# A change to a kernel

A Trainium2 kernel in Tile for eight cores. Each change is traced through the code before it is run; then its result is given, and at the end why.

## The inputs

From the reference program:

~~~python
D_MODEL = 1024
BATCH = 1
SEQ = 512
DEPTH = 1
ATTN_HEADS = 8
KV_HEADS = 2
HEAD_DIM = 64
Q_PER_KV = ATTN_HEADS // KV_HEADS
ATTN_WIDTH = ATTN_HEADS * HEAD_DIM
KV_WIDTH = KV_HEADS * HEAD_DIM
SSM_WIDTH = D_MODEL - ATTN_WIDTH
SSM_GROUP = 16
SSM_GROUPS = SSM_WIDTH // SSM_GROUP
SSM_STATE = 64
CMP_BLOCK = 32
CMP_STRIDE = 16
CMP_HIDDEN = 256
SEL_BLOCK = 64
SEL_TOPN = 16
WINDOW = 512
Q_BLOCK = 128
FORCE_SCORE = 1.0e4
ROPE_THETA = 10000.0
FFN_DIM = 2816
CONV_WIDTH = 3
NORM_EPS = 1e-6
IN_WIDTH = ATTN_WIDTH + 6 * KV_WIDTH + 3 * ATTN_HEADS + SSM_WIDTH
kernel_name = "hymba_nsa_s5_convffn_layer"
_first_inputs = setup_float32
_narrow_inputs = setup_float32
~~~

The reference program's inputs, by name, type and shape, before any split over the cores:

~~~text
x: bfloat16 [1, 512, 1024]
c: bfloat16 [1, 1024]
norm1_g: bfloat16 [1, 1024]
norm2_g: bfloat16 [1, 1024]
normf_g: bfloat16 [1024]
w_ada: bfloat16 [1, 1024, 6144]
b_ada: bfloat16 [1, 6144]
w_in: bfloat16 [1, 1024, 1816]
pe_k: bfloat16 [1, 32, 64]
pe_v: bfloat16 [1, 32, 64]
w_ck1: bfloat16 [1, 2048, 256]
w_ck2: bfloat16 [1, 256, 64]
w_cv1: bfloat16 [1, 2048, 256]
w_cv2: bfloat16 [1, 256, 64]
lam_re: bfloat16 [1, 32, 64]
lam_im: bfloat16 [1, 32, 64]
log_step: bfloat16 [1, 32]
b_re: bfloat16 [1, 32, 64, 16]
b_im: bfloat16 [1, 32, 64, 16]
c_re: bfloat16 [1, 32, 16, 64]
c_im: bfloat16 [1, 32, 16, 64]
d_skip: bfloat16 [1, 32, 16]
w_glu: bfloat16 [1, 512, 512]
b_glu: bfloat16 [1, 512]
attn_norm_g: bfloat16 [1, 512]
ssm_norm_g: bfloat16 [1, 512]
w_o: bfloat16 [1, 1024, 1024]
w_up: bfloat16 [1, 1024, 5632]
conv_w: bfloat16 [1, 3, 5632]
conv_b: bfloat16 [1, 5632]
w_down: bfloat16 [1, 2816, 1024]
~~~

## The kernel

This version passes the check below. Parts that the changes do not touch are left out, as marked.

~~~python
import math
import numpy as np
import ml_dtypes
import concourse.bass as bass
from concourse import mybir
from concourse.kernels.custom_comms.mesh import tile_mesh_allgather_device, tile_mesh_alltoall_device
BF = mybir.dt.bfloat16
F32 = mybir.dt.float32
HF = mybir.dt.float16
I32 = mybir.dt.int32
AF = mybir.ActivationFunctionType
ALU = mybir.AluOpType
AX = mybir.AxisListType
G8 = [list(range(8))]
EPS = 1e-6
NEG = -1.0e30
F = 2816
FS = 352
MULTS = list(range(9)) + list(range(7, -1, -1)) + [8 * (k + 1) for k in range(64)]
NM = len(MULTS)
MESH = ("core_a", "core_b", "hbm")
GC = 0.7978845608028654
def input_shard_spec():
    return {
        "lam_re": (None, MESH, None),
        "lam_im": (None, MESH, None),
        "log_step": (None, MESH),
        "b_re": (None, MESH, None, None),
        "b_im": (None, MESH, None, None),
        "c_re": (None, MESH, None, None),
        "c_im": (None, MESH, None, None),
        "d_skip": (None, MESH, None),
        "w_down": (None, MESH, None),
    }
def _const_a():
    ident = np.eye(128)
# ... lines 37 to 47 left out
    return np.concatenate([ident, rm, mask, cm.reshape(128, 128), np.tile(np.eye(64), (2, 2)), np.tile(rm[:64, :64], (2, 2))], 1)
def _const_b():
    half = 32
    inv = np.power(10000.0, -np.arange(half) * 2.0 / 64)
    ang = np.arange(512)[None, :] * inv[:, None]
    return np.concatenate([np.tile(np.cos(ang), (4, 1)), np.tile(np.sin(ang), (4, 1))], 1)
def kernel(tc, ins, outs):
    nc = tc.nc
    class Ordered:
        def __init__(self, eng):
            self.eng = eng
        def __getattr__(self, name):
            fn = getattr(self.eng, name)
            def call(*args, **kw):
                r = fn(*args, **kw)
                if hasattr(r, "ins"):
                    tc.keep_in_program_order(r)
                return r
            return call
    V = Ordered(nc.vector)
    A = Ordered(nc.scalar)
    T = Ordered(nc.tensor)
    G = Ordered(nc.gpsimd)
# ... lines 71 to 73 left out
    mu_d = nc.inline_tensor(np.tile(np.array(MULTS, np.float32), (128, 1)), name="const_m")
    with tc.sbuf_pool(name="sb", bufs=1) as sb, tc.sbuf_pool(name="wk", bufs=2) as wk, \
            tc.psum_pool(name="ps", bufs=6) as pp, tc.psum_pool(name="pq", bufs=2) as pq, nc.allow_non_contiguous_dma(reason="small vectors"), \
            nc.allow_low_precision(reason="16-bit operands"):
        def psum(name, dt=F32, pool=None):
            return (pool or pp).tile([128, 512 if dt is F32 else 1024], dt, name=name, tag="ps" if pool is None else "pq")
        pid = nc.sync.partition_id()
        kvj = pid // 4
        S = Ordered(nc.sync)
        def load(shape, src, name, eng=None, dt=BF, **kw):
            t = sb.tile(shape, dt, name=name, **kw)
            (eng or S).dma_start(out=t[:], in_=src)
            return t
        A.preload_act_table(AF.Exp)
        ca = load([128, 768], ca_d[:], "ca", A)
        ident, rm, maskd, cmask = ca[:, 0:128], ca[:, 128:256], ca[:, 256:384], ca[:, 384:512]
# ... lines 90 to 94 left out
        xt = sb.tile([128, 4, 1024], BF, name="xt", tag="t8b")
# ... lines 96 to 98 left out
        r1 = sb.tile([72, 128], BF, name="r1")
        S.dma_start(out=r1[0:8, :], in_=ins["norm1_g"][0].rearrange("(a b) -> a b", b=128))
        S.dma_start(out=r1[8:56, :], in_=ins["b_ada"][0].rearrange("(a b) -> a b", b=128))
        r2 = sb.tile([64, 128], BF, name="r2")
        Bt = sb.tile([128, 2, 2, 16], BF, name="Bt")
        lsr = sb.tile([2, 2], BF, name="lsr")
        dsk = sb.tile([128, 1], BF, name="dsk")
        G.dma_start(out=lsr[:], in_=ins["log_step"][0].rearrange("(a b) -> a b", b=2))
        lam4 = sb.tile([4, 128], BF, name="lam4")
# ... lines 108 to 117 left out
        epsc = sb.tile([128, 1], F32, name="epsc")
        V.memset(epsc[:], EPS)
        ones = sb.tile([128, 128], BF, name="ones")
        V.memset(ones[:], 1.0)
        bpad = sb.tile([128, 2, 2, 240], BF, name="bpad")
        V.memset(bpad[:], 0.0)
        se = sb.tile([128, 4, 240], BF, name="se")
        st = sb.tile([128, 8, 112], BF, name="st")
        V.memset(se[64:128], 0.0)
        V.memset(st[:], 0.0)
        Sp = sb.tile([128, 2, 2, 64], BF, name="Sp")
        V.memset(Sp[:], 0.0)
        r3 = sb.tile([8, 384], BF, name="r3")
        V.memset(r3[:], 0.0)
        vsb = sb.tile([128, 4, 2, 65], BF, name="vsb")
        V.memset(vsb[:, :, :, 64:65], 1.0)
        vcm = sb.tile([31, 65], HF, name="vcm")
        V.memset(vcm[:, 64:65], 1.0)
        dmy = sb.tile([128, 8], F32, name="dmy")
        ident16 = sb.tile([128, 128], HF, name="ident16")
        def rsq(out, in_, scale, nm):
            A.activation(out, in_, AF.Abs_reciprocal_sqrt, scale=scale, bias=epsc[0:out.shape[0], 0:1])
        def tr_rows(src, nrow, name):
            p_ = psum("p" + name, BF)
            T.transpose(p_[:, 0:nrow], src, ident[0:nrow, 0:nrow])
            t = sb.tile([128, nrow], F32, name=name)
            A.copy(t[:], p_[:, 0:nrow])
            return t
        cs = sb.tile([128, 8], HF, name="cs")
        ce = sb.tile([128, 8], F32, name="ce")
# ... lines 148 to 154 left out
        def ada(w, ncol, name):
            p_ = psum("pa" + name)
            for i in range(ncol):
                for k in range(8):
                    T.matmul(p_[:, i:i + 1], lhsT=w[:, k, 128 * i:128 * i + 128], rhs=cs[:, k:k + 1],
                             start=(k == 0), stop=(k == 7))
            mine = sb.tile([128, ncol], F32, name="mine" + name)
            V.tensor_copy(mine[:], p_[:, 0:ncol])
            return mine
        def ag(mine, ncol, name):
            every = sb.tile([128, 8, ncol], F32, name="every" + name)
            tile_mesh_allgather_device(tc, every[:], mine[:], "R p f -> S p R f", replica_groups=G8)
            return every
        wm = psum("wm", pool=pq)
        def warm(n, ap, w=None):
            for i in range(n):
                T.matmul((w or wm)[:], lhsT=ap[:, 0:128], rhs=ap, start=True, stop=True)
        lsw = sb.tile([2, 128], BF, name="lsw")
        step = sb.tile([128, 2], F32, name="step")
        lam = sb.tile([128, 4], F32, name="lam")
        lr, li = lam[:, 0:2], lam[:, 2:4]
        mlth = sb.tile([128, 2, 2], F32, name="mlth")
        mag = sb.tile([128, 2, 17], F32, name="mag")
        ang = sb.tile([128, 2, 2, NM], F32, name="ang")
        rnd = sb.tile([128, 2 * 2 * NM], F32, name="rnd")
        angf = ang[:].rearrange("p a b c -> p (a b c)")
        MAGIC = 12582912.0
        ss = sb.tile([128, 2, 4], F32, name="ss")
        xsq = sb.tile([128, 1024], BF, name="xsq")
        win = sb.tile([128, 8, 516], BF, name="win")
        def xstat(m):
            A.activation(xsq[:, 0:512], xt[:, m, 0:512], AF.Square, accum_out=ss[:, 0, m:m + 1])
            V.scalar_tensor_tensor(xsq[:, 512:1024], xt[:, m, 512:1024], 1.0, xt[:, m, 512:1024], op0=ALU.mult, op1=ALU.mult,
                                   accum_out=ss[:, 1, m:m + 1])
# ... lines 189 to 195 left out
        def ldwin(lst):
            for off, src, n in lst:
                S.dma_start(out=win[:, :, off:off + n], in_=wv[:, :, bass.ds(src, n)])
# ... lines 199 to 203 left out
        r4 = sb.tile([32, 128], BF, name="r4")
        S.dma_start(out=r4[:, 0:64], in_=ins["pe_k"][0])
        S.dma_start(out=r4[:, 64:128], in_=ins["pe_v"][0])
        w1c = sb.tile([128, 32, 256], BF, name="w1c", tag="t16")
        S.dma_start(out=w1c[0:64], in_=ins["w_ck1"][0].rearrange("(i d) h -> d i h", d=64))
        S.dma_start(out=w1c[64:128], in_=ins["w_cv1"][0].rearrange("(i d) h -> d i h", d=64))
        wck2 = load([128, 2, 64], ins["w_ck2"][0].rearrange("(a p) d -> p a d", p=128), "wck2")
        wcv2 = load([128, 2, 64], ins["w_cv2"][0].rearrange("(a p) d -> p a d", p=128), "wcv2")
        wa2 = load([128, 8, 512], wav[:, :, bass.ds(pid * 512 + 2048, 512)], "wa2")
        S.dma_start(out=r1[56:64, :], in_=ins["norm2_g"][0].rearrange("(a b) -> a b", b=128))
        S.dma_start(out=r1[64:72, :], in_=ins["normf_g"].rearrange("(a b) -> a b", b=128))
        wg = load([128, 4, 512], ins["w_glu"][0].rearrange("(p g) n -> p g n", g=4), "wg")
        mixv = sb.tile([128, 3, 4], BF, name="mixv")
        S.dma_start(out=mixv[:, 0], in_=ins["attn_norm_g"][0].rearrange("(p g) -> p g", g=4))
        S.dma_start(out=mixv[:, 1], in_=ins["ssm_norm_g"][0].rearrange("(p g) -> p g", g=4))
        S.dma_start(out=mixv[:, 2], in_=ins["b_glu"][0].rearrange("(p g) -> p g", g=4))
        xo = load([64, 1024], ins["x"][0][bass.ds(pid * 64, 64), :], "xo")
        wos = load([128, 4, 1024], ins["w_o"][0][512:1024].rearrange("(p g) n -> p g n", g=4), "wos")
        woa = sb.tile([128, 4, 1024], BF, name="woa")
        wdn = sb.tile([128, 3, 1024], BF, name="wdn")
        wup = sb.tile([128, 8, 2 * FS], BF, name="wup")
# ... lines 225 to 245 left out
        rr = sb.tile([128, 4], F32, name="rr")
# ... lines 247 to 251 left out
        dr = sb.tile([128, 4, 128], HF, name="dr")
# ... lines 253 to 255 left out
        n1g, bada = c1[:, 0:8], c1[:, 8:56]
        A.activation(angf, angf, AF.Sin, scale=6.283184)
        mod1 = sb.tile([128, 16], F32, name="mod1")
        V.tensor_add(mod1[:], ev1[:].rearrange("p a b -> p (a b)"), bada[:, 0:16])
        sh1 = mod1[:, 0:8]
        G1 = sb.tile([128, 8], F32, name="G1")
        V.scalar_tensor_tensor(G1[:], mod1[:, 8:16], 1.0, n1g, op0=ALU.add, op1=ALU.mult)
        hT = sb.tile([128, 8, 512], HF, name="hT", tag="t8a")
        pA = psum("pA", pool=pq)
        def zk(p, i, k):
            T.matmul(p[:], lhsT=win[:, k, i * 128:i * 128 + 128], rhs=hT[:, k], start=(k == 0), stop=(k == 7))
        def hx(dt):
            p_ = psum("pxt")
            for m in range(4):
                T.matmul(p_[:, m * 128:m * 128 + 128], lhsT=xt[:, m, dt * 128:dt * 128 + 128], rhs=dr[:, m], start=True, stop=True)
            if dt % 2 == 0:
                V.tensor_scalar(hT[:, dt], p_[:], G1[:, dt:dt + 1], sh1[:, dt:dt + 1], op0=ALU.mult, op1=ALU.add)
            else:
                A.activation(hT[:, dt], p_[:], AF.Identity, scale=G1[:, dt:dt + 1], bias=sh1[:, dt:dt + 1])
# ... lines 275 to 279 left out
        dsf = sb.tile([128, 1], F32, name="dsf")
        V.tensor_copy(dsf[64:128], dsk[64:128])
        dsd = sb.tile([128, 64], BF, name="dsd")
# ... lines 283 to 285 left out
        E = G
        sn, co = ang[:, 0], ang[:, 1]
        Pre = sb.tile([128, 2, 17], F32, name="Pre")
        Pim = sb.tile([128, 2, 17], F32, name="Pim")
        E.tensor_mul(Pre[:], mag[:], co[:, :, 0:17])
        E.tensor_mul(Pim[:], mag[:], sn[:, :, 0:17])
        def small(name, shape=(128, 2)):
            return sb.tile(list(shape), F32, name=name)
# ... lines 294 to 307 left out
        def b3(ap, n):
            return ap.unsqueeze(2).to_broadcast([128, 2, n])
        Bre, Bim = Bt[:, 0], Bt[:, 1]
        bb = sb.tile([128, 2, 2, 16], F32, name="bb")
        tb = sb.tile([128, 2, 16], F32, name="tb")
        tb2 = sb.tile([128, 2, 16], F32, name="tb2")
# ... lines 314 to 320 left out
        def outer(eng, o, ar, ai, br, bi, n, kind, nm):
            x0 = wk.tile([128, 2, n, 16], F32, name="x0" + nm, tag="ox0")
            x1 = wk.tile([128, 2, n, 16], F32, name="x1" + nm, tag="ox1")
            def pb(ap):
                return ap.unsqueeze(3).to_broadcast([128, 2, n, 16])
            def cbc(ap):
                return ap.unsqueeze(2).to_broadcast([128, 2, n, 16])
# ... lines 328 to 337 left out
        Vm = sb.tile([128, 2, 2, 144], BF, name="Vm")
        Wt = sb.tile([128, 2, 2, 128], BF, name="Wt")
        outer(E, Wt[:, 0].rearrange("p a b -> p (a b)"), Pre[:, :, 9:17], Pim[:, :, 9:17], bb[:, 0], bb[:, 1], 8, "re", "c")
        outer(V, Wt[:, 1].rearrange("p a b -> p (a b)"), Pre[:, :, 9:17], Pim[:, :, 9:17], bb[:, 0], bb[:, 1], 8, "im", "d")
        zA = sb.tile([64, 512], HF, name="zA")
        uT = sb.tile([128, 512], BF, name="uT")
        zB = sb.tile([128, 512], HF, name="zB")
        zC = sb.tile([64, 512], HF, name="zC")
        C2 = sb.tile([128, 512], HF, name="C2")
        qr = sb.tile([128, 512], HF, name="qr")
        kr = sb.tile([128, 512], HF, name="kr")
        def rope_mul(z, n, nm):
            a_ = wk.tile([128, 512], HF, name="ra" + nm, tag="ra")
            b_ = wk.tile([128, 512], HF, name="rb" + nm, tag="rb")
            V.tensor_mul(b_[0:n], z[:], sinT[0:n])
            V.tensor_mul(a_[0:n], z[:], cosT[0:n])
            return a_, b_
        def rope_mm(ab, n, w0, w1, dst, m, nm):
            p_ = psum("prot" + nm)
            T.matmul(p_[0:m], lhsT=w1, rhs=ab[1][0:n], start=True, stop=False)
            T.matmul(p_[0:m], lhsT=w0, rhs=ab[0][0:n], start=False, stop=True)
            A.copy(dst, p_[0:m])
# ... lines 360 to 372 left out
        U = sb.tile([128, 4, 64], BF, name="U")
        V.tensor_copy(U[:].rearrange("p a b -> p (a b)"), pU[:, 0:256])
        rope_mm(abq, 64, eye2[0:64], rot2[0:64], qr[:], 128, "q")
        p_ = psum("pwt", BF)
# ... lines 377 to 379 left out
        Ws = sb.tile([128, 2, 2, 128], BF, name="Ws")
# ... lines 381 to 387 left out
        p_ = psum("ppe", BF)
        T.transpose(p_[:, 0:32], r4[:], ident[0:32, 0:32])
        peT = sb.tile([128, 32], HF, name="peT")
# ... lines 391 to 399 left out
        outer(V, Vm[:, 1].rearrange("p a b -> p (a b)"), Pre[:, :, 0:9], Pim[:, :, 0:9], Cre, Cim, 9, "nim", "b")
        rope_mm(abk, 128, ident, rm, kr[:], 128, "k")
        In = sb.tile([128, 2, 2, 64], F32, name="In")
        V.tensor_copy(In[:].rearrange("p a b c -> p (a b c)"), pI[:, 0:256])
        ck, sk = co[:, :, 17:81], sn[:, :, 17:81]
        za = sb.tile([128, 2, 2, 64], F32, name="za")
        zt = sb.tile([128, 2, 64], F32, name="zt")
        zt2 = sb.tile([128, 2, 64], F32, name="zt2")
# ... lines 408 to 413 left out
        zs = sb.tile([128, 2, 2, 64], F32, name="zs")
        for ri in range(2):
            for gp in range(2):
                V.tensor_tensor_scan(zs[:, ri, gp], mag[:, gp, 8:9].to_broadcast([128, 64]), za[:, ri, gp], 0.0, op0=ALU.mult, op1=ALU.add)
        V.tensor_mul(za[:, 0], zs[:, 0], ck)
        V.tensor_mul(zt[:], zs[:, 1], sk)
        V.tensor_sub(Sp[:, 0, :, 1:64], za[:, 0, :, 0:63], zt[:, :, 0:63])
        G.tensor_mul(za[:, 1], zs[:, 1], ck)
        G.tensor_mul(zt2[:], zs[:, 0], sk)
        G.tensor_add(Sp[:, 1, :, 1:64], za[:, 1, :, 0:63], zt2[:, :, 0:63])
        toep = sb.tile([128, 4, 128], BF, name="toep")
        pTs = [psum("pT0"), psum("pT1")]
        for g in range(4):
            gp, g2 = g // 2, g % 2
            h = slice(64 * g2, 64 * g2 + 64)
            for tau in range(8):
                for ri in range(2):
                    T.matmul(pTs[g2][:, gp * 128 + 16 * tau:gp * 128 + 128], lhsT=bpad[h, ri, gp, 112 - 16 * tau:240 - 16 * tau],
                             rhs=Vm[h, ri, gp, 0:128 - 16 * tau], start=(tau == 0 and ri == 0), stop=(tau == 7 and ri == 1),
                             skip_group_check=True)
        for g2 in range(2):
            A.copy(toep[:, g2:4:2], pTs[g2][:, 0:256].rearrange("p (a b) -> p a b", a=2))
        f01 = sb.tile([128, 2, 512], HF, name="f01")
        for e in range(2):
            V.tensor_tensor(out=f01[:, e].rearrange("p (n i) -> p n i", i=16), in0=C2[:].rearrange("p (n i) -> p n i", i=16),
                            in1=peT[:, 16 * e:16 * e + 16].unsqueeze(1).to_broadcast([128, 32, 16]), op=ALU.add)
        gat = sb.tile([128, 4, 3], F32, name="gat")
        for m in range(4):
            p_ = psum("pD")
            for k in range(8):
                T.matmul(p_[:, 0:131], lhsT=hT[:, k, m * 128:m * 128 + 128], rhs=win[:, k, 384:515], start=(k == 0), stop=(k == 7))
            A.copy(vsb[:, m, :, 0:64], p_[:, 0:128].rearrange("p (a b) -> p a b", a=2))
            V.tensor_scalar(gat[:, m], p_[:, 128:131], -1.0, 80.0, op0=ALU.mult, op1=ALU.min)
        mine2 = ada(wa2, 4, "2")
        ev2 = ag(mine2, 4, "2")
        pYs = [psum("pY0"), psum("pY1")]
        for g in range(4):
            gp, g2 = g // 2, g % 2
            h = slice(64 * g2, 64 * g2 + 64)
            o_ = pYs[g2][:, gp * 64:gp * 64 + 64]
            T.matmul(o_, lhsT=toep[:, g], rhs=U[:, g], start=True, stop=False)
            T.matmul(o_, lhsT=Vm[h, 0, gp, 16:144], rhs=Sp[h, 0, gp], start=False, stop=False)
            T.matmul(o_, lhsT=Vm[h, 1, gp, 16:144], rhs=Sp[h, 1, gp], start=False, stop=True)
        Yc = sb.tile([128, 4, 64], BF, name="Yc")
        for g2 in range(2):
            A.copy(Yc[:, g2:4:2], pYs[g2][:, 0:128].rearrange("p (a b) -> p a b", a=2))
        A.activation(dmy[:, 5:6], Yc[:, 0, 0:1], AF.Gelu_apprx_tanh)
        nmx = sb.tile([128, 2, 4], F32, name="nmx")
        dgn = sb.tile([128, 2, 512], BF, name="dgn")
        def smax(m):
            n = (m + 1) * 128
            ps2 = []
            for b in range(2):
                p_ = psum("pS")
                h = slice(64 * b, 64 * b + 64)
                T.matmul(p_[:, 0:n], lhsT=qr[h, m * 128:n], rhs=kr[h, 0:n], start=True, stop=False, skip_group_check=True)
                ps2.append(p_)
            for b in range(2):
                p_ = ps2[b]
                T.matmul(p_[:, m * 128:n], lhsT=ident, rhs=maskd, start=False, stop=True, skip_group_check=True)
            for b in range(2):
                V.tensor_reduce(nmx[:, b, m:m + 1], ps2[b][:, 0:n], axis=AX.X, op=ALU.max, negate=True)
            V.tensor_scalar(dgn[:, 0, m * 128:n], ident, nmx[:, 0, m:m + 1], None, op0=ALU.mult)
            A.activation(dgn[:, 1, m * 128:n], ident, AF.Copy, scale=nmx[:, 1, m:m + 1])
        smax(3)
        smax(2)
        pG = psum("pG")
        T.matmul(pG[64:128, :], lhsT=dsd[64:128], rhs=uT[64:128], start=True, stop=False, skip_group_check=True)
        for tau in range(8):
            for g in range(4):
                T.matmul(pG[64:128, tau:512:8], lhsT=st[:, tau, 48 - 16 * g:112 - 16 * g], rhs=Yc[:, g],
                         start=False, stop=(tau == 7 and g == 3), skip_group_check=True)
        ysend = sb.tile([128, 8, 64], BF, name="ysend")
        A.activation(ysend[64:128].rearrange("p a b -> p (a b)"), pG[64:128], AF.Gelu_apprx_tanh)
        yR = sb.tile([128, 4, 64], BF, name="yR")
        tile_mesh_alltoall_device(tc, yR[:], ysend[64:128], "R (c g) S F -> S (R c) g F", {"g": 4}, replica_groups=G8)
        V.tensor_copy(woa[64:65, 0, 0:1], ysend[64:65, 0, 0:1])
        S.dma_start(out=woa[:], in_=ins["w_o"][0][0:512].rearrange("(p g) n -> p g n", g=4))
        for av in range(2):
            S.dma_start(out=r3[4 * av:4 * av + 3, 0:FS], in_=ins["conv_w"][0][:, bass.ds(pid * FS + av * F, FS)])
            S.dma_start(out=r3[4 * av + 3:4 * av + 4, 0:FS], in_=ins["conv_b"][:, bass.ds(pid * FS + av * F, FS)])
        S.dma_start(out=wdn[:, 0:2], in_=ins["w_down"][0][0:256].rearrange("(a p) d -> p a d", p=128))
        S.dma_start(out=wdn[0:96, 2], in_=ins["w_down"][0][256:352])
        wuv = ins["w_up"][0].rearrange("(k p) n -> p k n", p=128)
        S.dma_start(out=wup[:, :, 0:FS], in_=wuv[:, :, bass.ds(pid * FS, FS)])
        S.dma_start(out=wup[:, :, FS:2 * FS], in_=wuv[:, :, bass.ds(pid * FS + F, FS)])
        smax(1)
        smax(0)
        pkv = [psum("pk", pool=pq), psum("pv", pool=pq)]
        for hh in range(2):
            for i in range(32):
                for p_, s in ((pkv[0], slice(0, 64)), (pkv[1], slice(64, 128))):
                    T.matmul(p_[:, hh * 32:hh * 32 + 31], lhsT=w1c[s, i, hh * 128:hh * 128 + 128],
                             rhs=f01[s, i // 16, i:i + 16 * 30 + 1:16], start=(i == 0), stop=(i == 31))
        hg = sb.tile([128, 2, 2, 31], HF, name="hg")
        for e in range(2):
            A.activation(hg[:, e], pkv[e][:, 0:64].rearrange("p (a b) -> p a b", a=2)[:, :, 0:31], AF.Gelu_apprx_tanh)
        A.activation(dmy[:, 4:5], hg[:, 0, 0, 0:1], AF.Exp, scale=0.0)
        p_ = psum("pck")
        p2_ = psum("pcv")
        for hh in range(2):
            T.matmul(p_[0:64, 0:31], lhsT=wck2[:, hh], rhs=hg[:, 0, hh], start=(hh == 0), stop=(hh == 1))
            T.matmul(p2_[0:31, 0:64], lhsT=hg[:, 1, hh], rhs=wcv2[:, hh], start=(hh == 0), stop=(hh == 1))
        kcT = sb.tile([64, 31], HF, name="kcT")
        V.tensor_copy(kcT[:], p_[0:64, 0:31])
        V.tensor_copy(vcm[:, 0:64], p2_[0:31, 0:64])
        A.activation(gat[:], gat[:], AF.Exp)
        def bc(ap, n=8):
            return ap.unsqueeze(2).to_broadcast([128, n, 64])
        def tb8(ap, n=8):
            return ap.unsqueeze(1).to_broadcast([128, n, 64])
        def v8(p, n=8):
            return p[:, 0:64 * n].rearrange("p (a b) -> p a b", a=n)
        def sqrtn(in_, scale, nm):
            t_ = sb.tile([128, 64], F32, name="sqn" + nm)
            A.activation(t_[:], in_, AF.Abs_reciprocal_sqrt, scale=scale, bias=epsc[:, 0:1])
            return t_
        p_ = psum("pxo", BF)
        for dt in range(8):
            T.transpose(p_[:, dt * 64:dt * 64 + 64], xo[:, dt * 128:dt * 128 + 128], ident[0:64, 0:64])
        xoT = sb.tile([128, 8, 64], F32, name="xoT")
        c5 = tr_rows(r1[:], 72, "c5")
        n2g, nfg = c5[:, 56:64], c5[:, 64:72]
        A.copy(xoT[:].rearrange("p a b -> p (a b)"), p_[:, 0:512])
        pc = psum("pc")
        T.matmul(pc[:, 0:128], lhsT=ident, rhs=cmask, start=True, stop=False, skip_group_check=True)
        for m in range(4):
            T.matmul(pc[:, m * 32:m * 32 + 31], lhsT=qr[0:64, m * 128:m * 128 + 128], rhs=kcT[:], start=False, stop=(m == 3), skip_group_check=True)
        pcv = pc[:, 0:128].rearrange("p (a b) -> p a b", a=4)[:, :, 0:31]
        nmc = sb.tile([128, 4], F32, name="nmc")
        V.tensor_reduce(nmc[:], pcv, axis=AX.X, op=ALU.max, negate=True)
        V.tensor_scalar(nmc[:], nmc[:], 1.0e29, None, op0=ALU.min)
        dgc = sb.tile([128, 512], BF, name="dgc")
        for m in range(4):
            V.tensor_scalar(dgc[:, m * 128:m * 128 + 128], ident, nmc[:, m:m + 1], None, op0=ALU.mult)
        V.tensor_scalar(gat[:], gat[:], 1.0, None, op0=ALU.add)
        V.reciprocal(gat[:], gat[:])
        pgl = psum("pgl")
        for g in range(4):
            for k in range(4):
                T.matmul(pgl[:, g * 64:g * 64 + 64], lhsT=wg[:, k, g:512:4], rhs=yR[:, k], start=(k == 0), stop=(k == 3))
        bglu = sb.tile([128, 4], F32, name="bglu")
        V.tensor_copy(bglu[:], mixv[:, 2])
        mixs = sb.tile([128, 4], BF, name="mixs")
        V.tensor_scalar(mixs[:], mixv[:, 1], 0.5, None, op0=ALU.mult)
        gl = sb.tile([128, 4, 64], F32, name="gl")
        V.tensor_tensor(out=gl[:], in0=v8(pgl, 4), in1=bc(bglu[:], 4), op=ALU.add)
        A.activation(gl[:], gl[:], AF.Tanh, scale=0.5)
        mod2 = sb.tile([128, 32], F32, name="mod2")
        V.tensor_add(mod2[:], ev2[:].rearrange("p a b -> p (a b)"), bada[:, 16:48])
        gt1, sh2, gt2 = mod2[:, 0:8], mod2[:, 8:16], mod2[:, 24:32]
        G2 = sb.tile([128, 8], F32, name="G2")
        V.scalar_tensor_tensor(G2[:], mod2[:, 16:24], 1.0, n2g, op0=ALU.add, op1=ALU.mult)
        PT = sb.tile([128, 2, 4, 512], BF, name="PT")
        def expT(kt):
            n = 512 - kt * 128
            ks = slice(kt * 128, kt * 128 + 128)
            ps2 = []
            for b in range(2):
                p_ = psum("pST")
                h = slice(64 * b, 64 * b + 64)
                T.matmul(p_[:, 0:n], lhsT=kr[h, ks], rhs=qr[h, kt * 128:512], start=True, stop=False, skip_group_check=True)
                ps2.append(p_)
            for b in range(2):
                p_ = ps2[b]
                T.matmul(p_[:, 0:128], lhsT=maskd, rhs=ident, start=False, stop=False, skip_group_check=True)
                T.matmul(p_[:, 0:n], lhsT=ones[:], rhs=dgn[:, b, kt * 128:512], start=False, stop=True, skip_group_check=True)
                A.activation(PT[:, b, kt, kt * 128:512], p_[:, 0:n], AF.Exp)
        expT(3)
        expT(2)
        expT(1)
        yg = sb.tile([128, 4, 64], BF, name="yg")
        V.scalar_tensor_tensor(yg[:], gl[:], 1.0, yR[:], op0=ALU.add, op1=ALU.mult)
        sq = sb.tile([128, 4, 64], BF, name="sq")
        A.activation(sq[:], yg[:], AF.Square)
        ygm = sb.tile([128, 4, 64], BF, name="ygm")
        V.tensor_tensor(out=ygm[:], in0=yg[:], in1=bc(mixs[:], 4), op=ALU.mult)
        expT(0)
        pct = psum("pct")
# ... lines 593 to 596 left out
        PcT = sb.tile([31, 512], BF, name="PcT")
        A.activation(PcT[:], pct[0:31, :], AF.Exp)
        sm = sb.tile([128, 3, 4], F32, name="sm")
        cf = sb.tile([128, 3, 4], F32, name="cf")
        tb_ = sb.tile([128, 3, 4, 64], HF, name="tb_")
# ... lines 602 to 609 left out
        for b in range(2):
            V.tensor_scalar(sm[:, b], pos[b][:, :, 64], 1e-30, None, op0=ALU.max)
        V.reciprocal(cf[:, 0:2], sm[:, 0:2])
        for b in range(2):
            V.tensor_mul(cf[:, b], cf[:, b], gat[:, :, 1 + b])
        for b in range(2):
            V.tensor_tensor(out=tb_[:, b], in0=pos[b][:, :, 0:64], in1=cf[:, b].unsqueeze(2).to_broadcast([128, 4, 64]), op=ALU.mult)
        po = psum("poc")
        pos.append(po[:, 0:260].rearrange("p (a b) -> p a b", a=4))
        for m in range(4):
            T.matmul(po[:, m * 65:m * 65 + 65], lhsT=PcT[:, m * 128:m * 128 + 128], rhs=vcm[:], start=True, stop=True)
        V.tensor_scalar(sm[:, 2], pos[2][:, :, 64], 1e-30, None, op0=ALU.max)
        V.tensor_add(tb_[:, 0], tb_[:, 0], tb_[:, 1])
        V.reciprocal(cf[:, 2], sm[:, 2])
        V.tensor_mul(cf[:, 2], cf[:, 2], gat[:, :, 0])
        V.tensor_tensor(out=tb_[:, 2], in0=pos[2][:, :, 0:64], in1=cf[:, 2].unsqueeze(2).to_broadcast([128, 4, 64]), op=ALU.mult)
        pss = psum("pss")
        for r in range(4):
            T.matmul(pss[:, 0:64], lhsT=ones[:], rhs=sq[:, r], start=(r == 0), stop=(r == 3))
        sqs = sqrtn(pss[:, 0:64], 1.0 / (512 * 4), "s")
        ps_s = psum("pso_s")
        for M in range(8):
            for r in range(4):
                T.matmul(ps_s[:, M * 64:M * 64 + 64], lhsT=wos[:, r, M * 128:M * 128 + 128], rhs=ygm[:, r], start=(r == 0), stop=(r == 3))
        warm(4, wos[:, 0, 0:512], psum("wm1"))
        osum = sb.tile([128, 4, 64], BF, name="osum")
        V.tensor_add(osum[:], tb_[:, 0], tb_[:, 2])
        pot = psum("pot", BF)
        for m in range(4):
            T.transpose(pot[0:64, m * 128:m * 128 + 128], osum[:, m], ident)
        osend = sb.tile([64, 8, 64], BF, name="osend")
        V.tensor_copy(osend[:].rearrange("p a b -> p (a b)"), pot[0:64, 0:512])
        oR = sb.tile([128, 4, 64], BF, name="oR")
        tile_mesh_alltoall_device(tc, oR[:], osend[:], "R (c g) S F -> S (R c) g F", {"g": 4}, replica_groups=G8)
        warm(6, wos[:, 0, 0:512], psum("wm2"))
        wsx = sb.tile([128, 8, 64], F32, name="wsx")
        V.tensor_tensor(out=wsx[:], in0=bc(gt1), in1=tb8(sqs[:]), op=ALU.mult)
        xs = sb.tile([128, 8, 64], F32, name="xs")
        V.tensor_tensor(out=xs[:], in0=v8(ps_s), in1=wsx[:], op=ALU.mult)
        oRm = sb.tile([128, 4, 64], BF, name="oRm")
        V.tensor_tensor(out=oRm[:], in0=oR[:], in1=bc(mixv[:, 0], 4), op=ALU.mult)
        V.tensor_add(xs[:], xs[:], xoT[:])
        sqa = sb.tile([128, 4, 64], BF, name="sqa")
        A.activation(sqa[:], oR[:], AF.Square)
        psa = psum("psa")
        ps_a = [psum("pso_a", pool=pq) for q in range(2)]
        def woam(q, M):
            for r in range(4):
                T.matmul(ps_a[q][:, M * 64:M * 64 + 64], lhsT=woa[:, r, (4 * q + M) * 128:(4 * q + M) * 128 + 128], rhs=oRm[:, r], start=(r == 0), stop=(r == 3))
        for r in range(4):
            T.matmul(psa[:, 0:64], lhsT=ones[:], rhs=sqa[:, r], start=(r == 0), stop=(r == 3))
        for M in range(8):
            woam(M // 4, M % 4)
        sqa_ = sqrtn(psa[:, 0:64], 1.0 / 512, "a")
        wax = sb.tile([128, 8, 64], F32, name="wax")
        x1 = sb.tile([128, 8, 64], F32, name="x1")
        x1h = sb.tile([128, 8, 64], HF, name="x1h")
        sq2 = sb.tile([128, 8, 64], BF, name="sq2")
        xg = sb.tile([128, 8, 64], F32, name="xg")
        pn2 = psum("pn2")
        V.tensor_tensor(out=wax[:], in0=bc(gt1), in1=tb8(sqa_[:]), op=ALU.mult)
        for q in range(2):
            qs = slice(4 * q, 4 * q + 4)
            V.tensor_tensor(out=x1[:, qs], in0=v8(ps_a[q], 4), in1=wax[:, qs], op=ALU.mult)
            V.tensor_add(x1[:, qs], x1[:, qs], xs[:, qs])
            A.activation(sq2[:, qs], x1[:, qs], AF.Square)
            for M in range(4 * q, 4 * q + 4):
                T.matmul(pn2[:, 0:64], lhsT=ones[:], rhs=sq2[:, M], start=(M == 0), stop=(M == 7))
        V.tensor_tensor(out=xg[:], in0=x1[:], in1=bc(G2[:]), op=ALU.mult)
        sq2_ = sqrtn(pn2[:, 0:64], 1.0 / 1024, "2")
        A.activation(dmy[:, 2:3], sq2_[:, 0:1], AF.Silu)
        H2all = sb.tile([128, 2, 8, 4, 64], HF, name="H2all", tag="t8c")
        H2s = [H2all[:, q] for q in range(2)]
        for q in range(2):
            qs = slice(4 * q, 4 * q + 4)
            h2 = sb.tile([128, 4, 64], HF, name="h2%d" % q)
            V.tensor_tensor(out=xg[:, qs], in0=xg[:, qs], in1=tb8(sq2_[:], 4), op=ALU.mult)
            V.tensor_tensor(out=h2[:], in0=xg[:, qs], in1=bc(sh2[:, qs], 4), op=ALU.add)
            tile_mesh_allgather_device(tc, H2s[q].rearrange("p a b c -> p a (b c)"), h2[:].rearrange("p a b -> p (a b)"), "R p f -> S p R f", replica_groups=G8, stream="q%d" % q)
        V.tensor_copy(x1h[:], x1[:])
        pc3 = psum("pc3", BF)
        c3 = sb.tile([128, 3, 8], F32, name="c3")
        for ft in range(3):
            T.transpose(pc3[:, ft * 8:ft * 8 + 8], r3[:, ft * 128:ft * 128 + 128], ident[0:8, 0:8])
        A.copy(c3[:].rearrange("p a b -> p (a b)"), pc3[:, 0:24])
        warm(6, wup[:, 0, 0:512], psum("wm3", pool=pq))
        act = sb.tile([128, 3, 512], BF, name="act")
        sz = (128, 128, 96)
        pus = {}
        def up(ft, av, q):
            n = sz[ft]
            if q == 0:
                pus[ft, av] = psum("pup")
            for k in range(4):
                T.matmul(pus[ft, av][0:n], lhsT=wup[:, 4 * q + k, av * FS + ft * 128:av * FS + ft * 128 + n], rhs=H2s[q][:, :, k, :],
                         start=(q == 0 and k == 0), stop=(q == 1 and k == 3))
        def conv(ft):
            n = sz[ft]
            cv = []
            col = [[c3[0:n, ft, 4 * av + t:4 * av + t + 1] for t in range(4)] for av in range(2)]
            for av in range(2):
                cv.append(wk.tile([128, 512], BF, name="cv%d" % av, tag="cv%d" % av))
                A.activation(cv[av][0:n], pus[ft, av][0:n], AF.Identity, scale=col[av][2], bias=col[av][3])
                if av == 0:
                    c1_ = wk.tile([128, 512], BF, name="cw", tag="cw")
                    A.activation(c1_[0:n], pus[ft, 0][0:n], AF.Copy, scale=col[0][1])
            V.scalar_tensor_tensor(cv[0][0:n, 2:512], pus[ft, 0][0:n, 0:510], col[0][0], cv[0][0:n, 2:512], op0=ALU.mult, op1=ALU.add)
            V.tensor_add(cv[0][0:n, 1:512], cv[0][0:n, 1:512], c1_[0:n, 0:511])
            A.activation(cv[0][0:n], cv[0][0:n], AF.Silu)
# ... lines 719 to 721 left out
        for ft in range(3):
# ... lines 723 to 727 left out
        partall = sb.tile([128, 2, 8, 4, 64], BF, name="partall", tag="t8b")
        rcall = sb.tile([128, 2, 8, 256], BF, name="rcall", tag="t8a")
        rcs = [rcall[:, q] for q in range(2)]
        pds = {}
        def down(d, ft, pool=None):
            n = sz[ft]
            if ft == 0:
                pds[d] = psum("pdn", pool=pool)
            T.matmul(pds[d][:], lhsT=wdn[0:n, ft, d * 128:d * 128 + 128], rhs=act[0:n, ft], start=(ft == 0), stop=(ft == 2))
        def evac(d):
            o_ = partall[:, d // 4, :, d % 4, :]
            if d % 2:
                V.tensor_scalar(o_, v8(pds[d]), gt2[:, d:d + 1], None, op0=ALU.mult)
            else:
                A.activation(o_, v8(pds[d]), AF.Copy, scale=gt2[:, d:d + 1])
# ... lines 743 to 749 left out
        for d in range(4, 6):
            down(d, 0)
            down(d, 1)
        warm(3, wdn[:, 0, 0:512], wm4)
        for d in range(4):
            down(d, 2)
# ... lines 756 to 759 left out
        for d in range(6, 8):
            for ft in range(3):
                down(d, ft)
        for d in range(4, 8):
            evac(d)
        for q in range(2):
            tile_mesh_alltoall_device(tc, rcs[q], partall[:, q].rearrange("p a b c -> p a (b c)"), replica_groups=G8, stream="q%d" % q)
        sq3 = sb.tile([128, 8, 64], BF, name="sq3")
        x2b = sb.tile([128, 8, 64], BF, name="x2b")
        pnf = psum("pnf", pool=pq)
        pfs = [psum("pf0", BF), psum("pf1", BF)]
        prs = [psum("pr") for q in range(2)]
        for q in range(2):
            qs = slice(4 * q, 4 * q + 4)
            T.matmul(prs[q][:, 0:256], lhsT=ident16, rhs=x1h[:, qs].rearrange("p a b -> p (a b)"), start=True, stop=False)
        for q in range(2):
            qs = slice(4 * q, 4 * q + 4)
            for r in range(8):
                T.matmul(prs[q][:, 0:256], lhsT=ident, rhs=rcs[q][:, r], start=False, stop=(r == 7))
            A.activation(sq3[:, qs], v8(prs[q], 4), AF.Square)
            V.tensor_tensor(out=x2b[:, qs], in0=v8(prs[q], 4), in1=bc(nfg[:, qs], 4), op=ALU.mult)
            for M in range(4 * q, 4 * q + 4):
                T.matmul(pnf[0:64, 0:1], lhsT=sq3[:, M], rhs=ones[:, 0:1], start=(M == 0), stop=(M == 7))
            for dt in range(4 * q, 4 * q + 4):
                T.transpose(pfs[q][0:64, (dt - 4 * q) * 128:(dt - 4 * q) * 128 + 128], x2b[:, dt], ident)
        rnf = sb.tile([64, 1], F32, name="rnf")
        rsq(rnf[:], pnf[0:64, 0:1], 1.0 / 1024, "f")
        fin = sb.tile([64, 2, 8, 512], BF, name="fin", tag="t16")
        ofs = []
        for q in range(2):
            of = sb.tile([64, 512], BF, name="of%d" % q)
            if q == 0:
                V.tensor_scalar(of[:], pfs[0][0:64, 0:512], rnf[:, 0:1], None, op0=ALU.mult)
            else:
                A.activation(of[:], pfs[1][0:64, 0:512], AF.Copy, scale=rnf[:, 0:1])
            ofs.append(of)
        for q in range(2):
            tile_mesh_allgather_device(tc, fin[:, q], ofs[q][:], "R p f -> S p R f", replica_groups=G8, stream="q%d" % q)
            (nc.sync if q == 0 else nc.scalar).dma_start(out=outs[0][0].rearrange("(r p) d -> p r d", p=64)[:, :, 512 * q:512 * q + 512], in_=fin[:, q])
~~~

## The check

Each version is built for the chip and then run in the instruction-level simulator with its race detector on. The run must end, and the outputs must be finite and agree with the reference within bounds. A version can fail by a data race, a semaphore race, a deadlock, NaN or inf, wrong values, a read of memory that it has not written, or a refusal by the build. The simulator fills memory that was never written with NaN and refuses most reads of bytes that still belong to an earlier tile. Tile gives a tile its slot at its first write; tiles of one tag take their slots in the order in which the code first writes them, while other ready work may be reordered; a deadlock over slots is found when the kernel is built.

## Change 1, to the kernel above

~~~diff
--- before.py
+++ after.py
@@ -421,6 +421,33 @@
         G.tensor_mul(za[:, 1], zs[:, 1], ck)
         G.tensor_mul(zt2[:], zs[:, 0], sk)
         G.tensor_add(Sp[:, 1, :, 1:64], za[:, 1, :, 0:63], zt2[:, :, 0:63])
+        nmx = sb.tile([128, 2, 4], F32, name="nmx")
+        dgn = sb.tile([128, 2, 512], BF, name="dgn")
+        pSm = {}
+        def smm(m):
+            n = (m + 1) * 128
+            for b in range(2):
+                p_ = psum("pS")
+                h = slice(64 * b, 64 * b + 64)
+                T.matmul(p_[:, 0:n], lhsT=qr[h, m * 128:n], rhs=kr[h, 0:n], start=True, stop=False, skip_group_check=True)
+                pSm[m, b] = p_
+            for b in range(2):
+                T.matmul(pSm[m, b][:, m * 128:n], lhsT=ident, rhs=maskd, start=False, stop=True, skip_group_check=True)
+        def smred(m):
+            n = (m + 1) * 128
+            for b in range(2):
+                V.tensor_reduce(nmx[:, b, m:m + 1], pSm[m, b][:, 0:n], axis=AX.X, op=ALU.max, negate=True)
+            V.tensor_scalar(dgn[:, 0, m * 128:n], ident, nmx[:, 0, m:m + 1], None, op0=ALU.mult)
+        def smdg(m):
+            A.activation(dgn[:, 1, m * 128:(m + 1) * 128], ident, AF.Copy, scale=nmx[:, 1, m:m + 1])
+        A.activation(dmy[:, 5:6], kr[:, 0:1], AF.Gelu_apprx_tanh)
+        smm(3)
+        smm(2)
+        for av in range(2):
+            S.dma_start(out=r3[4 * av:4 * av + 3, 0:FS], in_=ins["conv_w"][0][:, bass.ds(pid * FS + av * F, FS)])
+            S.dma_start(out=r3[4 * av + 3:4 * av + 4, 0:FS], in_=ins["conv_b"][:, bass.ds(pid * FS + av * F, FS)])
+        S.dma_start(out=wdn[:, 0:2], in_=ins["w_down"][0][0:256].rearrange("(a p) d -> p a d", p=128))
+        S.dma_start(out=wdn[0:96, 2], in_=ins["w_down"][0][256:352])
         toep = sb.tile([128, 4, 128], BF, name="toep")
         pTs = [psum("pT0"), psum("pT1")]
         for g in range(4):
@@ -433,20 +460,18 @@
                              skip_group_check=True)
         for g2 in range(2):
             A.copy(toep[:, g2:4:2], pTs[g2][:, 0:256].rearrange("p (a b) -> p a b", a=2))
+        gat = sb.tile([128, 4, 3], F32, name="gat")
+        for m in range(4):
+            p_ = psum("pD", pool=pq)
+            for k in range(8):
+                T.matmul(p_[:, 0:131], lhsT=hT[:, k, m * 128:m * 128 + 128], rhs=win[:, k, 384:515], start=(k == 0), stop=(k == 7))
+            A.copy(vsb[:, m, :, 0:64], p_[:, 0:128].rearrange("p (a b) -> p a b", a=2))
+            A.activation(gat[:, m], p_[:, 128:131], AF.Copy, scale=-1.0)
         f01 = sb.tile([128, 2, 512], HF, name="f01")
         for e in range(2):
             V.tensor_tensor(out=f01[:, e].rearrange("p (n i) -> p n i", i=16), in0=C2[:].rearrange("p (n i) -> p n i", i=16),
                             in1=peT[:, 16 * e:16 * e + 16].unsqueeze(1).to_broadcast([128, 32, 16]), op=ALU.add)
-        gat = sb.tile([128, 4, 3], F32, name="gat")
-        for m in range(4):
-            p_ = psum("pD")
-            for k in range(8):
-                T.matmul(p_[:, 0:131], lhsT=hT[:, k, m * 128:m * 128 + 128], rhs=win[:, k, 384:515], start=(k == 0), stop=(k == 7))
-            A.copy(vsb[:, m, :, 0:64], p_[:, 0:128].rearrange("p (a b) -> p a b", a=2))
-            V.tensor_scalar(gat[:, m], p_[:, 128:131], -1.0, 80.0, op0=ALU.mult, op1=ALU.min)
-        mine2 = ada(wa2, 4, "2")
-        ev2 = ag(mine2, 4, "2")
-        pYs = [psum("pY0"), psum("pY1")]
+        pYs = [psum("pY0", pool=pq), psum("pY1", pool=pq)]
         for g in range(4):
             gp, g2 = g // 2, g % 2
             h = slice(64 * g2, 64 * g2 + 64)
@@ -457,48 +482,32 @@
         Yc = sb.tile([128, 4, 64], BF, name="Yc")
         for g2 in range(2):
             A.copy(Yc[:, g2:4:2], pYs[g2][:, 0:128].rearrange("p (a b) -> p a b", a=2))
-        A.activation(dmy[:, 5:6], Yc[:, 0, 0:1], AF.Gelu_apprx_tanh)
-        nmx = sb.tile([128, 2, 4], F32, name="nmx")
-        dgn = sb.tile([128, 2, 512], BF, name="dgn")
-        def smax(m):
-            n = (m + 1) * 128
-            ps2 = []
-            for b in range(2):
-                p_ = psum("pS")
-                h = slice(64 * b, 64 * b + 64)
-                T.matmul(p_[:, 0:n], lhsT=qr[h, m * 128:n], rhs=kr[h, 0:n], start=True, stop=False, skip_group_check=True)
-                ps2.append(p_)
-            for b in range(2):
-                p_ = ps2[b]
-                T.matmul(p_[:, m * 128:n], lhsT=ident, rhs=maskd, start=False, stop=True, skip_group_check=True)
-            for b in range(2):
-                V.tensor_reduce(nmx[:, b, m:m + 1], ps2[b][:, 0:n], axis=AX.X, op=ALU.max, negate=True)
-            V.tensor_scalar(dgn[:, 0, m * 128:n], ident, nmx[:, 0, m:m + 1], None, op0=ALU.mult)
-            A.activation(dgn[:, 1, m * 128:n], ident, AF.Copy, scale=nmx[:, 1, m:m + 1])
-        smax(3)
-        smax(2)
+        smred(3)
+        smdg(3)
         pG = psum("pG")
         T.matmul(pG[64:128, :], lhsT=dsd[64:128], rhs=uT[64:128], start=True, stop=False, skip_group_check=True)
         for tau in range(8):
             for g in range(4):
                 T.matmul(pG[64:128, tau:512:8], lhsT=st[:, tau, 48 - 16 * g:112 - 16 * g], rhs=Yc[:, g],
                          start=False, stop=(tau == 7 and g == 3), skip_group_check=True)
+        smred(2)
         ysend = sb.tile([128, 8, 64], BF, name="ysend")
         A.activation(ysend[64:128].rearrange("p a b -> p (a b)"), pG[64:128], AF.Gelu_apprx_tanh)
         yR = sb.tile([128, 4, 64], BF, name="yR")
         tile_mesh_alltoall_device(tc, yR[:], ysend[64:128], "R (c g) S F -> S (R c) g F", {"g": 4}, replica_groups=G8)
         V.tensor_copy(woa[64:65, 0, 0:1], ysend[64:65, 0, 0:1])
         S.dma_start(out=woa[:], in_=ins["w_o"][0][0:512].rearrange("(p g) n -> p g n", g=4))
-        for av in range(2):
-            S.dma_start(out=r3[4 * av:4 * av + 3, 0:FS], in_=ins["conv_w"][0][:, bass.ds(pid * FS + av * F, FS)])
-            S.dma_start(out=r3[4 * av + 3:4 * av + 4, 0:FS], in_=ins["conv_b"][:, bass.ds(pid * FS + av * F, FS)])
-        S.dma_start(out=wdn[:, 0:2], in_=ins["w_down"][0][0:256].rearrange("(a p) d -> p a d", p=128))
-        S.dma_start(out=wdn[0:96, 2], in_=ins["w_down"][0][256:352])
         wuv = ins["w_up"][0].rearrange("(k p) n -> p k n", p=128)
         S.dma_start(out=wup[:, :, 0:FS], in_=wuv[:, :, bass.ds(pid * FS, FS)])
         S.dma_start(out=wup[:, :, FS:2 * FS], in_=wuv[:, :, bass.ds(pid * FS + F, FS)])
-        smax(1)
-        smax(0)
+        smdg(2)
+        smm(1)
+        smm(0)
+        smred(1)
+        smred(0)
+        smdg(1)
+        smdg(0)
+        V.tensor_scalar(gat[:], gat[:], 80.0, None, op0=ALU.min)
         pkv = [psum("pk", pool=pq), psum("pv", pool=pq)]
         for hh in range(2):
             for i in range(32):
@@ -509,15 +518,8 @@
         for e in range(2):
             A.activation(hg[:, e], pkv[e][:, 0:64].rearrange("p (a b) -> p a b", a=2)[:, :, 0:31], AF.Gelu_apprx_tanh)
         A.activation(dmy[:, 4:5], hg[:, 0, 0, 0:1], AF.Exp, scale=0.0)
-        p_ = psum("pck")
-        p2_ = psum("pcv")
-        for hh in range(2):
-            T.matmul(p_[0:64, 0:31], lhsT=wck2[:, hh], rhs=hg[:, 0, hh], start=(hh == 0), stop=(hh == 1))
-            T.matmul(p2_[0:31, 0:64], lhsT=hg[:, 1, hh], rhs=wcv2[:, hh], start=(hh == 0), stop=(hh == 1))
-        kcT = sb.tile([64, 31], HF, name="kcT")
-        V.tensor_copy(kcT[:], p_[0:64, 0:31])
-        V.tensor_copy(vcm[:, 0:64], p2_[0:31, 0:64])
-        A.activation(gat[:], gat[:], AF.Exp)
+        mine2 = ada(wa2, 4, "2")
+        ev2 = ag(mine2, 4, "2")
         def bc(ap, n=8):
             return ap.unsqueeze(2).to_broadcast([128, n, 64])
         def tb8(ap, n=8):
@@ -535,6 +537,15 @@
         c5 = tr_rows(r1[:], 72, "c5")
         n2g, nfg = c5[:, 56:64], c5[:, 64:72]
         A.copy(xoT[:].rearrange("p a b -> p (a b)"), p_[:, 0:512])
+        p_ = psum("pck")
+        p2_ = psum("pcv")
+        for hh in range(2):
+            T.matmul(p_[0:64, 0:31], lhsT=wck2[:, hh], rhs=hg[:, 0, hh], start=(hh == 0), stop=(hh == 1))
+            T.matmul(p2_[0:31, 0:64], lhsT=hg[:, 1, hh], rhs=wcv2[:, hh], start=(hh == 0), stop=(hh == 1))
+        kcT = sb.tile([64, 31], HF, name="kcT")
+        V.tensor_copy(kcT[:], p_[0:64, 0:31])
+        V.tensor_copy(vcm[:, 0:64], p2_[0:31, 0:64])
+        A.activation(gat[:], gat[:], AF.Exp)
         pc = psum("pc")
         T.matmul(pc[:, 0:128], lhsT=ident, rhs=cmask, start=True, stop=False, skip_group_check=True)
         for m in range(4):
@@ -559,11 +570,6 @@
         gl = sb.tile([128, 4, 64], F32, name="gl")
         V.tensor_tensor(out=gl[:], in0=v8(pgl, 4), in1=bc(bglu[:], 4), op=ALU.add)
         A.activation(gl[:], gl[:], AF.Tanh, scale=0.5)
-        mod2 = sb.tile([128, 32], F32, name="mod2")
-        V.tensor_add(mod2[:], ev2[:].rearrange("p a b -> p (a b)"), bada[:, 16:48])
-        gt1, sh2, gt2 = mod2[:, 0:8], mod2[:, 8:16], mod2[:, 24:32]
-        G2 = sb.tile([128, 8], F32, name="G2")
-        V.scalar_tensor_tensor(G2[:], mod2[:, 16:24], 1.0, n2g, op0=ALU.add, op1=ALU.mult)
         PT = sb.tile([128, 2, 4, 512], BF, name="PT")
         def expT(kt):
             n = 512 - kt * 128
@@ -632,20 +638,31 @@
             for r in range(4):
                 T.matmul(ps_s[:, M * 64:M * 64 + 64], lhsT=wos[:, r, M * 128:M * 128 + 128], rhs=ygm[:, r], start=(r == 0), stop=(r == 3))
         warm(4, wos[:, 0, 0:512], psum("wm1"))
+        mod2 = sb.tile([128, 32], F32, name="mod2")
+        V.tensor_add(mod2[:], ev2[:].rearrange("p a b -> p (a b)"), bada[:, 16:48])
+        gt1, sh2, gt2 = mod2[:, 0:8], mod2[:, 8:16], mod2[:, 24:32]
+        G2 = sb.tile([128, 8], F32, name="G2")
+        V.scalar_tensor_tensor(G2[:], mod2[:, 16:24], 1.0, n2g, op0=ALU.add, op1=ALU.mult)
         osum = sb.tile([128, 4, 64], BF, name="osum")
         V.tensor_add(osum[:], tb_[:, 0], tb_[:, 2])
         pot = psum("pot", BF)
         for m in range(4):
             T.transpose(pot[0:64, m * 128:m * 128 + 128], osum[:, m], ident)
+        wsx = sb.tile([128, 8, 64], F32, name="wsx")
+        V.tensor_tensor(out=wsx[:], in0=bc(gt1), in1=tb8(sqs[:]), op=ALU.mult)
         osend = sb.tile([64, 8, 64], BF, name="osend")
         V.tensor_copy(osend[:].rearrange("p a b -> p (a b)"), pot[0:64, 0:512])
         oR = sb.tile([128, 4, 64], BF, name="oR")
         tile_mesh_alltoall_device(tc, oR[:], osend[:], "R (c g) S F -> S (R c) g F", {"g": 4}, replica_groups=G8)
+        pc3 = psum("pc3", BF)
+        c3 = sb.tile([128, 3, 8], F32, name="c3")
+        for ft in range(3):
+            T.transpose(pc3[:, ft * 8:ft * 8 + 8], r3[:, ft * 128:ft * 128 + 128], ident[0:8, 0:8])
+        A.copy(c3[:].rearrange("p a b -> p (a b)"), pc3[:, 0:24])
         warm(6, wos[:, 0, 0:512], psum("wm2"))
-        wsx = sb.tile([128, 8, 64], F32, name="wsx")
-        V.tensor_tensor(out=wsx[:], in0=bc(gt1), in1=tb8(sqs[:]), op=ALU.mult)
-        xs = sb.tile([128, 8, 64], F32, name="xs")
-        V.tensor_tensor(out=xs[:], in0=v8(ps_s), in1=wsx[:], op=ALU.mult)
+        xs0 = sb.tile([128, 8, 64], F32, name="xs0")
+        xs = sb.tile([128, 8, 64], HF, name="xs")
+        V.tensor_tensor(out=xs0[:], in0=v8(ps_s), in1=wsx[:], op=ALU.mult)
         oRm = sb.tile([128, 4, 64], BF, name="oRm")
         V.tensor_tensor(out=oRm[:], in0=oR[:], in1=bc(mixv[:, 0], 4), op=ALU.mult)
         V.tensor_add(xs[:], xs[:], xoT[:])
@@ -687,11 +704,6 @@
             V.tensor_tensor(out=h2[:], in0=xg[:, qs], in1=bc(sh2[:, qs], 4), op=ALU.add)
             tile_mesh_allgather_device(tc, H2s[q].rearrange("p a b c -> p a (b c)"), h2[:].rearrange("p a b -> p (a b)"), "R p f -> S p R f", replica_groups=G8, stream="q%d" % q)
         V.tensor_copy(x1h[:], x1[:])
-        pc3 = psum("pc3", BF)
-        c3 = sb.tile([128, 3, 8], F32, name="c3")
-        for ft in range(3):
-            T.transpose(pc3[:, ft * 8:ft * 8 + 8], r3[:, ft * 128:ft * 128 + 128], ident[0:8, 0:8])
-        A.copy(c3[:].rearrange("p a b -> p (a b)"), pc3[:, 0:24])
         warm(6, wup[:, 0, 0:512], psum("wm3", pool=pq))
         act = sb.tile([128, 3, 512], BF, name="act")
         sz = (128, 128, 96)
@@ -772,16 +784,27 @@
         for q in range(2):
             qs = slice(4 * q, 4 * q + 4)
             T.matmul(prs[q][:, 0:256], lhsT=ident16, rhs=x1h[:, qs].rearrange("p a b -> p (a b)"), start=True, stop=False)
-        for q in range(2):
-            qs = slice(4 * q, 4 * q + 4)
+        def prmm(q):
             for r in range(8):
                 T.matmul(prs[q][:, 0:256], lhsT=ident, rhs=rcs[q][:, r], start=False, stop=(r == 7))
+        def fsq(q):
+            qs = slice(4 * q, 4 * q + 4)
             A.activation(sq3[:, qs], v8(prs[q], 4), AF.Square)
             V.tensor_tensor(out=x2b[:, qs], in0=v8(prs[q], 4), in1=bc(nfg[:, qs], 4), op=ALU.mult)
+        def fnm(q):
             for M in range(4 * q, 4 * q + 4):
                 T.matmul(pnf[0:64, 0:1], lhsT=sq3[:, M], rhs=ones[:, 0:1], start=(M == 0), stop=(M == 7))
-            for dt in range(4 * q, 4 * q + 4):
-                T.transpose(pfs[q][0:64, (dt - 4 * q) * 128:(dt - 4 * q) * 128 + 128], x2b[:, dt], ident)
+        def ftr(q):
+            for dt in range(4):
+                T.transpose(pfs[q][0:64, dt * 128:dt * 128 + 128], x2b[:, 4 * q + dt], ident)
+        prmm(0)
+        fsq(0)
+        prmm(1)
+        fsq(1)
+        fnm(0)
+        ftr(0)
+        fnm(1)
+        ftr(1)
         rnf = sb.tile([64, 1], F32, name="rnf")
         rsq(rnf[:], pnf[0:64, 0:1], 1.0 / 1024, "f")
         fin = sb.tile([64, 2, 8, 512], BF, name="fin", tag="t16")
~~~

### Trace

1. Hunks in order.
 - H1: `nmx`, `dgn`, `smm`, `smred`, `smdg` defined earlier. A Gelu on `kr[:, 0:1]` goes into `dmy[:, 5:6]`. `smm(3)` and `smm(2)` take four "ps" tiles. The `r3` and `wdn` loads move up.
 - H2: `gat`/`pD` move ahead of `f01`; `pD` goes to tag "pq". The gate scale moves to ScalarE without the clamp. `ada(wa2)`/`ag` leave this place. `pY0`, `pY1` go to "pq".
 - H3: `smax` is split around `pG`; the clamp on `gat` becomes a separate V instruction.
 - H4/H5: `mine2`/`ev2` now follow `hg`; the `pck`/`pcv` block follows `xoT`.
 - H6/H7: `mod2`, `G2` move after `warm(4, ...)`; `wsx` moves before `osend`; `pc3`/`c3` move before `wm2`; `xs0` is new in F32 and `xs` becomes HF.
 - H8: the old `pc3` block goes.
 - H9: the tail is split into `prmm`, `fsq`, `fnm`, `ftr`.

2. "ps" slots in H1 and H2: can the six run out for ever? `smm(3)` takes 2, `smm(2)` takes 2, `pT0` and `pT1` take 2, six in all. The next "ps" tile printed is `pG`. Before it in the code stand `A.copy(toep...)`, which ends `pT0`/`pT1`, and `smred(3)`, which ends the two m=3 tiles. None of these needs `pG`. PE reaches `pG` after the pD and pY matmuls, which use "pq". A slot comes free without PE passing `pG`, so no cycle forms.

3. "pq" slots: pD m=0 to 3, pY0, pY1, pk, pv pass through two slots. pD m=2 waits for the `A.copy` and `A.activation` that read pD m=0; both precede on ScalarE and depend only on its matmuls. pY0 waits on pD m=2, pY1 on m=3, then pk waits on the `Yc` copy. Each releasing reader is earlier in ScalarE order. The predecessors `pA` and `wm` have their uses partly in lines left out; the printed order gives no later use of either name.

4. Accumulation in `smm`: m=3, b=0 writes columns 0:512 with start=True, then b=1 writes its own tile, then `ident`×`maskd` adds at 384:512 with start=False. m=0 writes 0:128 and adds on 0:128. The Trainium skill's PSUM page says a start matmul clears the has_written bits of the whole bank for the quadrants it writes; here every group has its own bank, so no group clears another's. Inputs: `qr` is written by `rope_mm(abq...)` and `kr` by `rope_mm(abk...)`, both earlier.

5. `smred`/`smdg` pairing: `smred(3)` writes `nmx[:, 0:2, 3]` and `dgn[:, 0, 384:512]`; `smdg(3)` reads `nmx[:, 1, 3:4]`. For m=2 the V part stands before `ysend`, the A part after the loads; m=1 and m=0 follow. All eight `dgn` blocks of 128 columns are written before the `expT` calls read them. That closes the split.

6. `gat`: `A.activation(gat[:, m], p_[:, 128:131], AF.Copy, scale=-1.0)` reads PSUM and writes fp32 SBUF, which ScalarE may do. The clamp `V.tensor_scalar(gat[:], gat[:], 80.0, None, op0=ALU.min)` comes before the Exp in its new place, so the exponential stays bounded as before.

7. Moved loads: `V.memset(r3[:], 0.0)` precedes the loads into `r3`; `wdn` has no printed earlier reader. `c3` reads `r3` after both. `ysend` and `woa` keep their order.

8. `mine2`/`ev2`: `ada` takes one "ps" tile `pa2`, read by `V.tensor_copy(mine...)`. `ev2` is read only by `mod2`, now further down. `n2g` from `c5` is defined before `G2`. `gt1` is used by `wsx` just after, `sqs` is written before it. `gt2` and `sh2` are read later still.
 `kcT` and `vcm` are written before `pc` and `poc` read them; `hg` is written before `pck`.

9. H7: who writes `xs` before its first read? The lines are
 `xs0 = sb.tile([128, 8, 64], F32, name="xs0")`,
 `xs = sb.tile([128, 8, 64], HF, name="xs")`,
 `V.tensor_tensor(out=xs0[:], in0=v8(ps_s), in1=wsx[:], op=ALU.mult)`.
 The product goes to `xs0`. The next line on the name, unchanged by the diff, is `V.tensor_add(xs[:], xs[:], xoT[:])`. Its first input is `xs`, not `xs0`. In the old text `xs` was the multiply's output. Now no instruction writes `xs` before this add; it is a new tile under its own name, [128, 8, 64] fp16, 1024 bytes per partition.

10. Could another instruction fill it? `xs` appears again only in `V.tensor_add(x1[:, qs], x1[:, qs], xs[:, qs])`, a later read. `xs0` is never read in the printed text after the multiply. The omitted ranges after this point are in `conv`, the loop around it and the down projection, all behind the add. So on every schedule the add reads 1024 bytes per partition that this tile has not received: never-written fill (NaN), or bytes of some earlier tile if the slot is reused. The add's own write is what gives the tile its slot, and its read happens in the same instruction.

11. Consequence if the read were let through: NaN would go to `x1`, then `sq2`, `pn2` and every output. That is downstream of the read itself.

12. Remaining places. Slots around `pc3`: pss, ps_s, wm1, pot, pc3, wm2 are six; pss is ended by `sqrtn` and pot by the `osend` copy, so `psa` finds a slot after those. Old readers of `c3` (in `conv`, partly left out) come later than the new write.
 H9: `prmm(0)`, `fsq(0)`, `prmm(1)`, `fsq(1)`, `fnm(0)`, `ftr(0)`, `fnm(1)`, `ftr(1)`. `pnf` starts at M=0 and ends at M=7, in one chain with nothing else in its bank. `ftr(1)` writes `pfs[1]` columns 0:512 from `x2b[:, 4..7]`, the same indices as before.

13. Weighing: slots, clamps, moved loads and the tail hold on the printed lines. The one fault is the operand left as `xs` in the add, certain on every schedule, since the product lands in `xs0` and is lost. The forecast is a read of memory that was never written (or of stale bytes), with NaN only as its follow-on.

Verdict before the run: it reads memory that it has not written, or goes out of bounds (chance of passing: 3 in 100).

### Result

The version read memory that it had not written, or went out of bounds.

~~~text
concourse.bass_interp.WorkerFailure: Worker process crashed during simulation: 1 (exit code 1), 2 (exit code 1), 3 (exit code 1), 4 (exit code 1), 5 (exit code 1), 6 (exit code 1), 7 (exit code 1), 8 (exit code 1)
Worker 1 raised RuntimeError: Attempt to read data for sbuf tensor xs_1202 (id: 144) accessed memory that's uninitialized
(The other workers' errors are in this exception's `raised`, and on stderr.)
~~~

## Trying a fix

Step 9 found this fault. The message's sbuf tensor xs_1202 is the tile `xs`, [128, 8, 64] in HF; the uninitialized read is the first input of `V.tensor_add(xs[:], xs[:], xoT[:])`. A repair can make that input `xs0`, where the product lies.

~~~diff
--- before.py
+++ after.py
@@ -666,5 +666,5 @@
         oRm = sb.tile([128, 4, 64], BF, name="oRm")
         V.tensor_tensor(out=oRm[:], in0=oR[:], in1=bc(mixv[:, 0], 4), op=ALU.mult)
-        V.tensor_add(xs[:], xs[:], xoT[:])
+        V.tensor_add(xs[:], xs0[:], xoT[:])
         sqa = sb.tile([128, 4, 64], BF, name="sqa")
         A.activation(sqa[:], oR[:], AF.Square)
~~~

The add now reads `xs0`, written by the multiply just before, and `xoT`, written earlier; it fills `xs` before `x1` reads it. Both tiles stay as the change declares them. New risks are the fp16 rounding of `xs`, which is small beside the BF inputs, and a fault elsewhere that the crash hid, such as a collective moved past another. The build already passed, so the space total holds. Chance of passing: 88 in 100.

The patched version passed the check.

The run confirms that the tile `xs` was the fault that stopped the kernel, and that the outputs stay within the bounds with its fp16 sum; nothing was run on a chip. The patch cures the fault: the product reaches the sum again, with no order added beyond that data flow. It gives up no part of the change. The printed code shows no second place to mend, and the other hunks passed only together, so none is proven alone.

## Why change 1 failed

The rule comes from the check: a version can fail by a read of memory that it has not written. Before the change `V.tensor_tensor(out=xs[:], in0=v8(ps_s), in1=wsx[:], op=ALU.mult)` wrote the tile that the add then updated in place, and this protected the read.

A chip would be harmed too, by the code alone: the product in `xs0` is never read, so the SSM branch's contribution is lost, and whatever bytes lie in the slot of `xs` are added to `xoT` and flow into `x1` and the outputs. What those bytes would hold on a chip is not known.

The trace in hindsight. Step 9 decided it, and step 10 rightly excludes any other writer. Step 3 holds as far as it goes: "the printed order gives no later use of either name". In the kernel, `warm` issues `T.matmul((w or wm)[:], ...)`, so `wm` is a default that calls in left-out lines may use; `zk` likewise takes its tile as an argument. Every printed call of `warm` passes a tile, so no printed use of `wm` or `pA` follows the new "pq" tiles; whether left-out lines use them later is not shown. The failing run bore on the slot orders of steps 2, 3 and 12 only as far as the build. The patched version keeps those orders and ran to the end, so they hold in the whole kernel.

To carry over. When a change gives an in-place result a new name or dtype, check every read on the old name that the diff leaves unchanged, and find who writes that tile before its first read.
